# A change to a kernel

A Trainium2 kernel in raw Bass. Each change is traced through the code before it is run; then its result is given, and at the end why.

## The inputs

From the reference program:

~~~python
D_MODEL = 1024
BATCH = 1
SEQ = 256
DEPTH = 1
NORM_EPS = 1e-5
GLA_HEADS = 4
GLA_DK = 128
GLA_DV = 256
GLA_GATE_RANK = 16
GLA_TAU = 16.0
GLA_CHUNK = 64
SWA_Q_HEADS = 16
SWA_KV_HEADS = 2
SWA_GROUP = SWA_Q_HEADS // SWA_KV_HEADS
SWA_HEAD_DIM = 64
SWA_WINDOW = 128
ROPE_THETA = 10000.0
N_EXPERTS = 32
TOP_K = 4
D_FF = D_MODEL
SWIGLU_LIMIT = 7.0
SWIGLU_ALPHA = 1.702
MOE_BLOCK = 256
SPLIT_SIZES = (
    GLA_HEADS * GLA_DK,
    GLA_HEADS * GLA_DK,
    GLA_HEADS * GLA_DV,
    GLA_HEADS * GLA_DV,
    GLA_GATE_RANK,
    SWA_Q_HEADS * SWA_HEAD_DIM,
    SWA_KV_HEADS * SWA_HEAD_DIM,
    SWA_KV_HEADS * SWA_HEAD_DIM,
    D_MODEL,
    D_MODEL,
)
D_IN = sum(SPLIT_SIZES)
kernel_name = "hybrid_gla_swa_sink_moe"
_drawn_inputs = setup_inputs
def setup_inputs(seed: int = 0) -> dict:
    key = jax.random.key(seed)
    ks = jax.random.split(key, 20)
    f32 = jnp.float32
    L = DEPTH
    def nrm(k, shape, scale):
        return jax.random.normal(k, shape, f32) * scale
    return {
        "x": nrm(ks[0], (BATCH, SEQ, D_MODEL), 1.0),
        "g_mix": 1.0 + nrm(ks[1], (L, D_MODEL), 0.02),
        "w_in": nrm(ks[2], (L, D_MODEL, D_IN), D_MODEL ** -0.5),
        "b_in": nrm(ks[3], (L, D_IN), 0.02),
        "w_gla_gate": nrm(ks[4], (L, GLA_GATE_RANK, GLA_HEADS * GLA_DK), GLA_GATE_RANK ** -0.5),
        "b_gla_gate": nrm(ks[5], (L, GLA_HEADS * GLA_DK), 0.5),
        "g_gla_head": 1.0 + nrm(ks[6], (L, GLA_DV), 0.02),
        "w_gla_out": nrm(ks[7], (L, GLA_HEADS * GLA_DV, D_MODEL), (GLA_HEADS * GLA_DV) ** -0.5),
        "sinks": nrm(ks[8], (L, SWA_Q_HEADS), 1.0),
        "w_swa_out": nrm(ks[9], (L, SWA_Q_HEADS * SWA_HEAD_DIM, D_MODEL), (SWA_Q_HEADS * SWA_HEAD_DIM) ** -0.5),
        "w_out": nrm(ks[10], (L, D_MODEL, D_MODEL), D_MODEL ** -0.5),
        "g_ffn": 1.0 + nrm(ks[11], (L, D_MODEL), 0.02),
        "w_router": nrm(ks[12], (L, D_MODEL, N_EXPERTS), D_MODEL ** -0.5),
        "b_router": nrm(ks[13], (L, N_EXPERTS), 0.01),
        "w_e1": nrm(ks[14], (L, N_EXPERTS, D_MODEL, 2 * D_FF), D_MODEL ** -0.5),
        "b_e1": nrm(ks[15], (L, N_EXPERTS, 2 * D_FF), 0.01),
        "w_e2": nrm(ks[16], (L, N_EXPERTS, D_FF, D_MODEL), D_FF ** -0.5),
        "b_e2": nrm(ks[17], (L, N_EXPERTS, D_MODEL), 0.01),
        "g_final": 1.0 + nrm(ks[18], (D_MODEL,), 0.02),
    }
def setup_inputs(seed=0):
    import zlib
    import numpy as np
    out = dict(_drawn_inputs(seed))
    spreads = {}
    factors = {'g_gla_head': 3.36, 'sinks': 3.502, 'b_e1': 8.0, 'b_e2': 8.0, 'g_final': 2.907}
    for name, (base, spread) in spreads.items():
        noise = np.random.default_rng([zlib.crc32(name.encode()), seed]).standard_normal(out[name].shape)
        drawn = base * np.exp(spread * noise) if base else spread * noise
        out[name] = __import__('jax').numpy.asarray(drawn.astype(out[name].dtype))
    for name, factor in factors.items():
        out[name] = (out[name] * factor).astype(out[name].dtype)
    return out
~~~

## The kernel

This version passes the check below. Parts that the changes do not touch are left out, as marked.

~~~python
from contextlib import ExitStack
import numpy as np
import concourse.bass as bass
from concourse import mybir
ALU = mybir.AluOpType
ACT = mybir.ActivationFunctionType
F32 = mybir.dt.float32
F32R = mybir.dt.float32r
BF16 = mybir.dt.bfloat16
U32 = mybir.dt.uint32
I32 = mybir.dt.int32
AX_X = mybir.AxisListType.X
P = 128
D = 1024
SEQ = 256
TT = SEQ // P
KT = D // P
EPS = 1e-5
# ... lines 19 to 30 left out
NE = 32
TOPK = 4
SLOTS = 64
PASSES = SEQ // SLOTS
LIMIT = 7.0
ALPHA = 1.702
FT = D // P
BW = 512
NSLOT = 16
SLOTW = 2048
# ... lines 41 to 44 left out
CHW = 2 * SLOTW
NCHUNK = NSLOT // 2
CH1, CH2 = 4, 2
CH = CH1 + CH2
UNROLL = 4
BY_HALF = 4
AH = BW // 2
F_ORDER = [0, 1, 4, 5, 2, 3, 6, 7]
PLACE = [6, 7, 4, 5, 0, 1, 2, 3, 8, 9, 10, 11]
HELD = len(PLACE)
# ... lines 55 to 71 left out
C_GMIX, C_BQ, C_BK, C_BGA, C_BGB, C_BGATE, C_GFFN, C_BLR = 0, 8, 12, 16, 24, 32, 36, 44
C_EPS = 45
# ... lines 74 to 84 left out
T_THR = T_IOTA + SLOTS
T_HOT = T_THR + PASSES
# ... lines 87 to 106 left out
def program(nc, x, wblk, wskv, wgate, cv, rows, brow, tab, wrout, be1, be2, gfin, wexp, out):
    with ExitStack() as ctx:
# ... lines 109 to 125 left out
        GR = EXT1[:, 0:SLOTW].rearrange("p (i d) -> p i d", i=TT)
        X = EXT1[:, SLOTW:CHW].rearrange("p (i d) -> p i d", i=TT)
        SQ = EXT2[:, 0:SLOTW].rearrange("p (i d) -> p i d", i=TT)
        SQR = EXT2[:, SLOTW:CHW].rearrange("p (i d) -> p i d", i=TT)
        MX = sb("MX", [P, 4 * D])
# ... lines 131 to 140 left out
        BRW = sb("BRW", [P, 2, BW])
# ... lines 142 to 144 left out
        BE1 = sb("BE1", [3 * NE, 2 * D], BF16)
# ... lines 146 to 157 left out
        def col(c, n=1, p=P):
            return CV[0:p, c:c + n]
        def small(a, n):
            return SM[:, a:a + n]
        S_SS, S_VAR, S_SD, S_RS = small(0, 2), small(2, 2), small(4, 2), small(6, 2)
        S_MX = [small(10 + 4 * b, 4) for b in range(2)]
        S_NM = [small(18 + 4 * b, 4) for b in range(2)]
        S_SUM = [small(26 + 4 * b, 4) for b in range(2)]
# ... lines 166 to 169 left out
        S_GS, S_GVAR, S_GSD, S_GRS = (TAB[:, T_COS + 8 * n:T_COS + 8 * n + 8] for n in range(4))
# ... lines 171 to 180 left out
        S_SQ, S_PRE = small(66, 4), small(70, 1)
        DEAD = TAB[:, T_ONE:T_IOTA]
        IDX = [DEAD[:, 608 + 8 * i:616 + 8 * i].bitcast(U32) for i in range(TT)]
        NBI = DEAD[:, 624:625].bitcast(I32)
# ... lines 185 to 199 left out
        AT = DEAD[:, 0:BW]
        OH = AT[:, 0:TT * TOPK * NE].rearrange("p (i k e) -> p i k e", i=TT, k=TOPK)
        OG = OH
        LGP = AT[:, 0:SEQ]
        LG = AT[:, 256:256 + TT * NE].rearrange("p (i e) -> p i e", i=TT)
        BIG = AT[:, 320:320 + TT * NE].rearrange("p (i e) -> p i e", i=TT)
        MK = AT[:, 384:384 + TT * NE // 2].bitcast(BF16).rearrange("p (i e) -> p i e", i=TT)
        SGM = [AT[:, h * AH:(h + 1) * AH] for h in range(2)]
        SELG = AT[:, AH:2 * AH].rearrange("p (i r c) -> p i r c", i=TT, r=2)
        SEL = DEAD[:, BW:BW + SLOTS].bitcast(BF16).rearrange("p (i c) -> p i c", i=TT)
        SELE = DEAD[0:3 * NE, BW + SLOTS:BW + SLOTS + SLOTS // 2].bitcast(BF16)
        END0, END1 = (ring[:, PLACE[c] * CHW:(PLACE[c] + 1) * CHW] for c in range(2))
        GF = END0[:, 0:D]
        XG = END0[:, D:3 * D].rearrange("p (i d) -> p i d", i=TT)
        OUTB = END1[:, 0:2 * D].rearrange("p (i d) -> p i d", i=TT)
        BE1R = HTf[0:NE, :]
        BE2R = HTf[NE:2 * NE, 0:D].rearrange("p (g w) -> p g w", g=2)
        BE2 = BRW[0:3 * NE, :, SEQ:2 * SEQ].bitcast(BF16)
        SELT = BRW[:, 0, 0:SEQ]
        GLU = BRW[:, 1, 0:AH]
        LIN = ROW[:, R_HEAD:R_HEAD + AH]
        XP = [MX[:, n * D:(n + 1) * D].bitcast(BF16).rearrange("p (i d) -> p i d", i=TT) for n in range(3)]
        XTf, Y = MX[:, 3 * D:3 * D + BW], MX[:, 3 * D + BW:4 * D]
        XT = XTf.rearrange("p (k c) -> p k c", k=KT)
        REST = [XTf, Y]
        KVf = KVRAW.rearrange("p i d -> p (i d)")
        KDf = KD.rearrange("p i d -> p (i d)")
# ... lines 227 to 232 stand in the diff
        be_in, gfin_in = sem("be_in"), sem("gfin_in")
        unit_in = [sem(f"unit_in{q}") for q in range(len(W_SLOTS))]
        hi_ready = sem("hi_ready")
        lo_v, lo_p = sem("lo_v"), sem("lo_p")
        first_used = sem("first_used")
        bias_in = [sem(f"bias_in{q}") for q in range(2)]
# ... lines 239 to 256 left out
        rsf, xg_ready, out_a = sem("rsf"), sem("xg_ready"), sem("out_a")
# ... lines 258 to 267 left out
        c3_in, c4_in = sem("c3_in"), sem("c4_in")
        half_used = sem("half_used")
        resid_done, cnt_read = sem("resid_done"), sem("cnt_read")
        chunk_used = sem("chunk_used")
        sel_ready, xg_full, xt_ready = sem("sel_ready"), sem("xg_full"), sem("xt_ready")
        u_read, glu_ready, sgm_ready, act_ready = sem("u_read"), sem("glu_ready"), sem("sgm_ready"), sem("act_ready")
        y_ready, at_full, at_ready = sem("y_ready"), sem("at_full"), [sem(f"at_ready{h}") for h in range(2)]
        selg_ready, selT_full, selT_a, selT_b = sem("selg_ready"), sem("selT_full"), sem("selT_a"), sem("selT_b")
        sele_ready, be1_ready = sem("sele_ready"), sem("be1_ready")
        xp1, rest1, xp2, xp3 = sem("xp1"), sem("rest1"), sem("xp2"), sem("xp3")
        moe_done, xf_ready, ssqf, varf, sdf, out_ready, out_done = (
            sem("moe_done"), sem("xf_ready"), sem("ssqf"), sem("varf"), sem("sdf"), sem("out_ready"), sem("out_done"))
# ... lines 280 to 319 left out
        def _(sp):
            for i in range(TT):
                sp.dma_start(X[:, i, :], x[i * P:(i + 1) * P, :]).then_inc((x_in, x_in1)[i], 16)
            def bias(n):
# ... lines 324 to 341 left out
            for u in range(NU):
# ... lines 343 to 352 left out
                if u == 6:
                    sp.dma_start(WG[0:RANK, :], wgate).then_inc(row_in, 16)
                    sp.dma_start(ROW[:], rows.partition_broadcast(P)).then_inc(row_in, 16)
# ... lines 356 to 372 left out
            def load(c, turn=0):
                s, dst = slot_of(c)
                n = turn * (UNROLL * CH) + c
                sp.wait_ge(chunk_used, n - HELD + 1)
                if n >= NE * CH - 3:
# ... lines 378 to 380 left out
                    sp.dma_start(dst[:, half:CHW], chunk_in(n)[:, half:CHW]).then_inc(rest_in, 16)
# ... lines 382 to 385 left out
                elif c % (UNROLL * CH) == UNROLL * CH - 2:
                    sp.sem_inc(c4_in, 16)
                if c % CH == CH - 1:
                    sp.sem_inc(half_in, 16)
            def load_pair(turn, p0, c):
                even, odd, dst = pair_of(c)
                sp.wait_ge(chunk_used, turn * (UNROLL * CH) + c + 1 - HELD + 1)
# ... lines 393 to 396 left out
                elif c == UNROLL * CH - 2:
                    sp.sem_inc(c4_in, 16)
                if c % CH == CH - 2:
                    sp.sem_inc(half_in, 16)
            def load_body(turn, p0):
                for c in range(0, UNROLL * CH, 2):
# ... lines 403 to 411 left out
            def refill_by_half(n):
                s, dst = slot_of(n + HELD)
                src = chunk_in(n + HELD)
                half = CHW // 2
                sp.wait_ge(half_used, n + 1)
                sp.dma_start(dst[:, 0:half], src[:, 0:half]).then_inc(slot_in[s], 16)
                sp.wait_ge(chunk_used, n + 1)
                sp.dma_start(dst[:, half:CHW], src[:, half:CHW]).then_inc(slot_in[s], 16)
            for n in range(BY_HALF):
                refill_by_half(n)
            for n in range(HELD + BY_HALF, 2 * UNROLL * CH - HELD):
                load(n)
            for c in range(HELD, 2 * HELD, 2):
                load_pair(1, UNROLL * CH // 2, c)
# ... lines 426 to 434 stand in the diff
            with sp.If(passes > 1):
                sp.wait_ge(c3_in, 16 * (NE // UNROLL))
                sp.wait_ge(c4_in, 16 * (NE // UNROLL))
                sp.wait_ge(half_in, 16 * NE)
# ... lines 439 to 445 stand in the diff
                sp.dma_start(out[i * P:(i + 1) * P, BW:D], OUTB[:, i, BW:D]).then_inc(out_done, 16)
                if i == 0:
                    sp.wait_ge(out_a, 1)
                    sp.dma_start(out[0:P, 0:BW], OUTB[:, 0, 0:BW]).then_inc(out_done, 16)
            sp.wait_ge(out_done, 2 * 16 * TT)
        @block.gpsimd
        def _(pool):
# ... lines 453 to 457 left out
            def gr_finish(u):
                n, m = (u - 14) // 2, u % 2
                part = GR[:, m, n * BW:(n + 1) * BW]
                pool.wait_ge(gr_sig, u - 13)
                nc.gpsimd.tensor_tensor(part, part, SIG[:, m * BW:(m + 1) * BW], ALU.mult).then_inc(gr_half, 1)
                pool.wait_ge(gr_half, u - 13)
                pv = part.rearrange("p (h d) -> p h d", h=2)
# ... lines 465 to 485 left out
        def _(pe):
            mm = nc.tensor.matmul
# ... lines 488 to 654 left out
            def gla_scores():
# ... lines 656 to 658 left out
                for h in range(GH):
                    w0, w1, w2 = (w[:, h * SEQ:(h + 1) * SEQ] for w in (W0, W1, W2))
# ... lines 661 to 704 left out
            def part_logits(n):
                for g in range(4):
                    k = 4 * n + g
                    pe.wait_ge(xnT_ready, k // 2 + 1)
                    last = mm(PS[g * NE:(g + 1) * NE, 4, 0:SEQ], WR[:, k, :], xnT[:, k, :], start=(n == 0), stop=(n == 1),
                              skip_group_check=True)
# ... lines 711 to 736 left out
            mm(PS[:, 4, 2 * NE:3 * NE], ones, MK[:, 1, :], start=False, stop=True).then_inc(rank_full, 1)
# ... lines 738 to 743 left out
            def gather():
                for k in range(KT):
                    for n in range(3 * TT):
                        last = mm(PS[:, 7, k * SLOTS:(k + 1) * SLOTS], XP[n // TT][:, n % TT, k * P:(k + 1) * P],
                                  SEL[:, n % TT, :], start=(n == 0), stop=(n == 3 * TT - 1))
                last.then_inc(xg_full, 1)
            def scatter(i):
                for n in range(2):
                    rows = slice(n * SLOTS, (n + 1) * SLOTS)
                    last = mm(bk(2 * i + n), SELT[rows, i * P:(i + 1) * P], Y[rows, :],
                              start=False, stop=True, skip_group_check=True)
                return last
            def both_halves(b, lhsT, rhs, start, stop):
                for g in range(2):
                    last = mm(PS[g * SLOTS:(g + 1) * SLOTS, b, :], lhsT, rhs[:, g * 512:(g + 1) * 512],
                              start=start, stop=stop)
                return last
# ... lines 761 to 764 left out
            gather()
            pe.wait_ge(be1_ready, 1)
            pe.wait_ge(be2_ready, 1)
            pe.wait_ge(cnt_read, 1)
            pe.wait_ge(xs_ready, 1)
            def activation_t(h):
# ... lines 771 to 781 stand in the diff
            def chunk(turn, n):
                s, data = slot_of(n)
                per_turn = UNROLL * CH // HELD
                halves = 1 if s in HALVED and not (turn is FIRST and n < HELD) else 0
                pe.wait_ge(slot_in[s], 16 * (turn * per_turn + n // HELD + 1 + halves))
                return data
            def final_chunk(turns, n):
                s, data = slot_of(n)
                per_turn = UNROLL * CH // HELD
# ... lines 791 to 793 left out
            def first_product(w, c, halfway=None, early=False):
                for kk in range(4):
# ... lines 796 to 798 left out
                    last = both_halves(4 + c // 2, XT[:, k, :], w[:, kk * D:(kk + 1) * D], False, k == KT - 1)
                    if early and kk == 1:
                        last.then_inc(half_used, 1)
                return last
            def expert_start(turn, j):
                e = turn * UNROLL + j
                pe.wait_ge(sele_ready, e + 1)
                pe.wait_ge(selT_a, e + 1)
# ... lines 807 to 825 stand in the diff
                pe.wait_ge(selg_ready, e + 1)
                for i in range(TT):
                    last = nc.tensor.transpose(PS[:, 4, AH + i * P:AH + (i + 1) * P], SELG[:, i], ident)
                last.then_inc(selT_full, 1)
            def expert_end(done, weights, successor=True, halves=None, early=False):
                if successor:
                    pe.wait_ge(sel_ready, done + 1)
                    gather()
                w = weights(3)
# ... lines 835 to 859 stand in the diff
                    if j < UNROLL - 1:
                        expert_end(turn * UNROLL + j + 1, lambda c: chunk(turn, j * CH + c), early=turn is FIRST and j == 0)
            def end_of_turn(turns, successor=True):
                expert_end(turns * UNROLL, lambda c: final_chunk(turns, (UNROLL - 1) * CH + c), successor, 16 * turns)
            turn_of(FIRST)
            pe.wait_ge(np_ready, 1)
            passes = pe.value_load(NBI[0:1, 0:1], min_val=1, max_val=PASSES)
            with pe.Fori(1, passes * (NE // UNROLL)) as turn:
# ... lines 868 to 879 stand in the diff
            steps = [0]
            def link(ins):
                steps[0] += 1
                ins.then_inc(act_step, 1)
                act.wait_ge(act_step, steps[0])
            def split(u):
# ... lines 886 to 888 left out
                fn(h_unit(u, True), w_unit(u), ACT.Copy).then_inc(hi_ready, 1)
            act.dma_start(TAB[:, 0:T_SWA], tab[:, 0:T_SWA]).then_inc(ident_in, 16)
            act.dma_start(CV[:], cv).then_inc(cv_in, 16)
            def preload(func):
                fn(S_PRE, TAB[:, T_ID:T_ID + 1], func).then_inc(act_step, 1)
# ... lines 894 to 896 left out
            preload(ACT.Sqrt)
            for i in range(TT):
                act.wait_ge((x_in, x_in1)[i], 16)
                fn(SQ[:, i, :], X[:, i, :], ACT.Square, accum_out=S_SS[:, i:i + 1]).then_inc(ssq0, 1)
            act.wait_ge(var0, 1)
            fn(S_SD, S_VAR, ACT.Sqrt).then_inc(sd0, 1)
            split(0)
            for a in range(4):
                act.wait_ge(ht_raw, 2 * (a + 1))
                fn(HT_R[:, 2 * a:2 * a + 2, :], HTL[:, 2 * a:2 * a + 2, :], ACT.Copy).then_inc(ht_hi, 1)
# ... lines 907 to 912 left out
            fn(LRT[0:RANK, :], PS[0:RANK, 3, 0:SEQ], ACT.Copy).then_inc(lr_ready, 1)
            def feature_major(i, dst, c, func):
                for half in range(2):
                    u = 2 * i + half
                    act.wait_ge(pj_full[u % NPJ], u // NPJ + 1)
                    for f in range(2):
                        n = 2 * half + f
                        last = fn(dst[half][:, f * SEQ:(f + 1) * SEQ], PS[:, u % NPJ, f * SEQ:(f + 1) * SEQ], func,
                                  bias=col(c + n))
                    last.then_inc(pj_free[u % NPJ], 1)
            act.wait_ge(z_full, 1)
            for h in range(GH):
                fn(TMP[:, h * SEQ:(h + 1) * SEQ], PS[:, 6 + h // 2, (h % 2) * SEQ:(h % 2 + 1) * SEQ], ACT.Identity,
                   bias=col(C_BGATE + h)).then_inc(z_ready, 1)
# ... lines 927 to 930 left out
            fn(W1, W1, ACT.Ln, bias=1.0).then_inc(gate_sp, 1)
# ... lines 932 to 934 left out
            for a in range(2):
                act.wait_ge(qt_full, a + 1)
                fn(qT[:, 2 * a:2 * a + 2, :], PS[:, 4 + a, :].rearrange("p (k t) -> p k t", k=2), ACT.Copy).then_inc(qt_cp, 1)
            split(13)
            def swa_exp(n):
# ... lines 940 to 942 left out
                for hh in range(HG):
                    fn(SS[:, q, hh, 0:ns], SS[:, q, hh, 0:ns], ACT.Exp, bias=S_NM[q][:, hh:hh + 1],
                       accum_out=S_SUM[q][:, hh:hh + 1])
                fn(S_ES[q], S_DS[q], ACT.Exp).then_inc(sw_exp, 1)
# ... lines 947 to 951 left out
            def gr_sigmoid(u):
# ... lines 953 to 956 left out
                fn(SIG[:, m * BW:(m + 1) * BW], GR[:, m, n * BW:(n + 1) * BW], ACT.Sigmoid).then_inc(gr_sig, 1)
            def block_decays():
# ... lines 959 to 962 left out
                fn(v0[:, :, P:SEQ], b0[:, :, P:SEQ], ACT.Exp, scale=1.0 / TAU).then_inc(decay_out, 1)
                for n, w in ((2, W1), (3, W2)):
                    act.wait_ge(decay_in, n)
                    fn(w, w, ACT.Exp, scale=1.0 / TAU).then_inc(decay_out, 1)
            def near_decays():
                act.wait_ge(decay_in, 4)
                act.wait_ge(decay_out, 1)
                fn(B, TMP, ACT.Exp, scale=1.0 / TAU).then_inc(decay_out, 1)
                act.wait_ge(decay_out, 4)
                fn(TMP, TMP, ACT.Exp, scale=-1.0 / TAU).then_inc(decay_out, 1)
# ... lines 973 to 984 left out
            def high_t(dst, full, done):
                for a in range(4):
                    act.wait_ge(full, a + 1)
                    fn(dst[:, 2 * a:2 * a + 2, :], PS[:, 4 + a, :].rearrange("p (k t) -> p k t", k=2), ACT.Copy).then_inc(done, 1)
# ... lines 989 to 996 left out
            for h in range(GH):
                act.wait_ge(gla_o, h + 1)
                act.wait_ge(gla_sq, TT * h)
                for i in range(TT):
                    fn(PS[:, 3, i * GDV:(i + 1) * GDV], PS[:, 4 + h, i * GDV:(i + 1) * GDV], ACT.Square,
                       accum_out=S_GS[:, TT * h + i:TT * h + i + 1]).then_inc(gla_sq, 1)
            act.wait_ge(gla_var, 1)
            fn(S_GSD, S_GVAR, ACT.Sqrt).then_inc(gla_sd, 1)
# ... lines 1005 to 1012 left out
            for c in range(2):
                act.wait_ge(mix_ready, c + 1)
                fn(MIX2[0][:, 2 * c:2 * c + 2, :].rearrange("p k t -> p (k t)"), MIX[c], ACT.Copy).then_inc(mix_hi, 1)
            split(NU - 3)
            split(NU - 2)
            for c in range(2, 4):
                act.wait_ge(mix_ready, c + 1)
                fn(MIX2[0][:, 2 * c:2 * c + 2, :].rearrange("p k t -> p (k t)"), MIX[c], ACT.Copy).then_inc(mix_hi, 1)
# ... lines 1021 to 1024 left out
            def square(q):
                evacuated(act, 2 * NB - 4 + q)
                n, i = q // 2, q % 2
                fn(x_part(XP[0], q), x_part(X, q), ACT.Square, accum_out=S_SQ[:, 2 * i + n:2 * i + n + 1]).then_inc(ssq1, 1)
            def high(q):
                fn(x_part(XP[0], q), x_part(X, q), ACT.Copy).then_inc(xp1, 1)
            def middle(q):
                act.wait_ge(rest1, q + 1)
                fn(x_part(XP[1], q), REST[q % 2], ACT.Copy).then_inc(xp2, 1)
# ... lines 1034 to 1040 left out
            fn(S_SD, S_SS, ACT.Sqrt, scale=1.0 / D, bias=col(C_EPS)).then_inc(sd1, 1)
            middle(2 * TT - 1)
            for i in range(TT):
                act.wait_ge(top_ready, i + 1)
                fn(S_EG[i], S_V8[i][:, 0:TOPK], ACT.Exp, bias=S_NV[i], accum_out=S_ES4[i]).then_inc(eg_ready, 1)
            act.wait_ge(np_ready, 1)
            passes = act.value_load(NBI[0:1, 0:1], min_val=1, max_val=PASSES)
            with act.Fori(0, passes) as b:
                with act.Fori(0, NE) as e:
                    done = b * NE + e
                    for h in range(2):
                        part = slice(h * AH, (h + 1) * AH)
                        act.wait_ge(glu_ready, done * 2 + h + 1)
                        fn(SGM[h], GLU, ACT.Sigmoid, scale=ALPHA).then_inc(sgm_ready, 1)
                        act.wait_ge(at_full, done * 2 + h + 1)
                        if h == 0:
                            act.wait_ge(selT_full, done + 1)
                        fn(AT[:, part], bk(4 + h, AH), ACT.Copy).then_inc(at_ready[h], 1)
                        if h == 0:
# ... lines 1060 to 1083 stand in the diff
        def _(dve):
            v = nc.vector
            steps = [0]
            def link(ins):
                steps[0] += 1
                ins.then_inc(dve_step, 1)
                dve.wait_ge(dve_step, steps[0])
            def mean_eps(ssq, var, n, count_sem, count, done):
                dve.wait_ge(count_sem, count)
                v.tensor_scalar(var, ssq, 1.0 / n, EPS, ALU.mult, ALU.add).then_inc(done, 1)
# ... lines 1094 to 1096 left out
            mean_eps(S_SS, S_VAR, D, ssq0, TT, var0)
            dve.wait_ge(sd0, 1)
            link(v.reciprocal(S_RS, S_SD))
            dve.wait_ge(ident_in, 16)
            for i in range(TT):
                v.tensor_scalar(DIAG[:, i * P:(i + 1) * P], ident, S_RS[:, i:i + 1], None, ALU.mult).then_inc(diag_ready, 1)
            dve.wait_ge(cv_in, 16)
            dve.wait_ge(rsr_full, 1)
            link(v.tensor_copy(RSR, PS[:, 3, 0:SEQ]))
            for a in range(4):
                dve.wait_ge(xt_full, a + 1)
                for k in range(2 * a, 2 * a + 2):
                    v.scalar_tensor_tensor(HTL[:, k, :], PS[:, 4 + a, (k % 2) * SEQ:(k % 2 + 1) * SEQ],
                                           col(C_GMIX + k), RSR, ALU.mult, ALU.mult).then_inc(ht_raw, 1)
# ... lines 1111 to 1123 left out
            def bias_part(part, dst, raw, base, done):
                places = [dst[(base + n) % 3 * NE:((base + n) % 3 + 1) * NE] for n in range(3)]
                if part == 2:
                    v.tensor_copy(places[0], raw).then_inc(done, 1)
# ... lines 1128 to 1148 left out
            def rotate(src, dst, n, i, done):
# ... lines 1150 to 1162 left out
                last.then_inc(done, 1)
                dve.wait_ge(done, i + 1)
# ... lines 1165 to 1237 left out
            v.tensor_copy(KTT[:].rearrange("p g t -> p (g t)"), bk(3)).then_inc(kt_ready, 1)
# ... lines 1239 to 1310 left out
            def rest_t(pair, full, done):
                dve.wait_ge(full, 4)
                for a in range(4):
# ... lines 1314 to 1318 left out
                    v.tensor_tensor(pair[1][:, 2 * a:2 * a + 2, :], PS[:, 4 + a, :].rearrange("p (k t) -> p k t", k=2), hi,
                                    ALU.subtract).then_inc(done, 1)
# ... lines 1321 to 1356 left out
            for i in (13, 14):
                for half in range(2):
# ... lines 1359 to 1361 left out
                    v.tensor_tensor(MIX[c], bk(u % NPJ), MIX[c], ALU.mult).then_inc(pj_free[u % NPJ], 1)
# ... lines 1363 to 1375 left out
            for i in (15, 16):
                for half in range(2):
# ... lines 1378 to 1380 left out
                    v.tensor_tensor(GB[c], bk(u % NPJ), GB[c], ALU.mult).then_inc(pj_free[u % NPJ], 1)
                    evacuated(dve, u)
                    v.tensor_tensor(MIX[c], MIX[c], GB[c], ALU.add).then_inc(mix_ready, 1)
# ... lines 1384 to 1392 left out
            v.memset(SELT[0:SLOTS, :], 0.0).then_inc(selT_a, 1)
            v.memset(SELT[SLOTS:P, :], 0.0).then_inc(selT_b, 1)
            gffn = col(C_GFFN, KT)
            for i in (17, 18):
                for m in range(TT):
# ... lines 1398 to 1400 left out
                    v.tensor_tensor(xs, bk(u % NPJ), xs, ALU.add).then_inc(pj_free[u % NPJ], 1)
# ... lines 1402 to 1406 left out
            v.tensor_reduce(S_SS, S_SQ.rearrange("p (i n) -> p i n", i=TT), AX_X, ALU.add).then_inc(var1, 1)
# ... lines 1408 to 1431 left out
            v.tensor_reduce(MK, OH.rearrange("p i k e -> p i e k"), AX_X, ALU.max).then_inc(mask_ready, 1)
            dve.wait_ge(mask_ready, 1)
            v.tensor_scalar(BIG, MK, -1e6, 1e6, ALU.mult, ALU.add)
            link(v.tensor_copy(S_RP[:, :, 1:2], left))
            link(v.tensor_tensor(S_RP[:, :, 2:3], left, S_RP[:, :, 1:2], ALU.subtract))
            dve.wait_ge(rank_full, 1)
            link(v.tensor_tensor(RK[:, :, 0:NE], BIG, PS[:, 4, 0:TT * NE].rearrange("p (i e) -> p i e", i=TT), ALU.add))
            x_bank = PS[:, 7, :].rearrange("p (k c) -> p k c", k=KT)
            def scale_bank(b):
                return PS[:, b, 0:SLOTS].unsqueeze(1).broadcast_to([P, KT, SLOTS])
            iota = TAB[:, T_IOTA:T_IOTA + SLOTS].unsqueeze(1).broadcast_to([P, TT, SLOTS])
            iota2 = TAB[:, T_IOTA:T_IOTA + SLOTS].unsqueeze(1).unsqueeze(1).broadcast_to([P, TT, 2, SLOTS])
            def spread(a):
                return a.broadcast_to([P, a.shape[1], SLOTS])
            def spread2(a):
                return a.unsqueeze(3).broadcast_to([P, TT, 2, SLOTS])
            def hot(a):
                return TAB[0:3 * NE, a].broadcast_to([3 * NE, SLOTS])
# ... lines 1450 to 1452 left out
            v.tensor_copy(SELE, hot(slice(T_HOT, T_HOT + 1))).then_inc(sele_ready, 1)
            v.tensor_reduce(S_CNT, PS[:, 4, 2 * NE:3 * NE], AX_X, ALU.max).then_inc(cnt_read, 1)
            dve.wait_ge(xp3, 2 * TT)
            dve.wait_ge(rsb_full, 1)
            v.tensor_tensor(XT, scale_bank(5), spread(gffn.unsqueeze(2)), ALU.mult).then_inc(xs_ready, 1)
# ... lines 1458 to 1464 stand in the diff
            link(last)
            dve.wait_ge(cnt_read, 1)
            link(v.tensor_scalar(S_CMP, TAB[:, T_THR:T_THR + PASSES], S_CNT, None, ALU.is_lt))
            link(v.tensor_reduce(S_NP, S_CMP, AX_X, ALU.add))
            v.tensor_copy(NBI[:], S_NP).then_inc(np_ready, 1)
            dve.wait_ge(eg_ready, TT)
            for i in range(TT):
                last = v.reciprocal(S_RG[i], S_ES4[i])
            link(last)
            for i in range(TT):
                last = v.tensor_scalar(S_GT[i], S_EG[i], S_RG[i], None, ALU.mult)
            link(last)
            gates = SM[:, 44:44 + 4 * TT].rearrange("p (i k) -> p i k", i=TT)
            link(v.tensor_tensor(OG, OH, gates.unsqueeze(3).broadcast_to(top), ALU.mult))
            link(v.tensor_reduce(GT_, OG.rearrange("p i k e -> p i e k"), AX_X, ALU.add))
            v.memset(LIN, 0.0).then_inc(act_ready, 1)
            dve.wait_ge(np_ready, 1)
            passes = dve.value_load(NBI[0:1, 0:1], min_val=1, max_val=PASSES)
            with dve.Fori(0, passes) as b:
                with dve.Fori(0, NE) as e:
                    done = b * NE + e
# ... lines 1486 to 1492 stand in the diff
                        n = done * 2 + h + 1
                        dve.wait_ge(chunk_used, done * CH + 2 * (h + 1))
                        dve.wait_ge(act_ready, n)
                        v.tensor_scalar(GLU, PS[:, 4 + h, 0:AH], LIMIT, None, ALU.min).then_inc(glu_ready, 1)
                        v.tensor_scalar(LIN, PS[:, 4 + h, AH:BW], -LIMIT, LIMIT, ALU.max, ALU.min).then_inc(u_read, 1)
                        dve.wait_ge(glu_ready, n)
                        dve.wait_ge(u_read, n)
                        v.scalar_tensor_tensor(LIN, LIN, 1.0, GLU, ALU.add, ALU.mult).then_inc(lin_ready, 1)
# ... lines 1501 to 1503 left out
                        if h == 0:
                            dve.wait_ge(selT_full, done + 1)
                            dve.wait_ge(scattered, done + 1)
                            dve.wait_ge(at_ready[0], done + 1)
                            v.tensor_copy(SELT[SLOTS:P, :], PS[SLOTS:P, 4, AH:AH + SEQ]).then_inc(selT_b, 1)
                    dve.wait_ge(xg_full, done + 2)
                    v.tensor_tensor(XT, x_bank, spread(gffn.unsqueeze(2)), ALU.mult).then_inc(xs_ready, 1)
# ... lines 1511 to 1532 stand in the diff
    from concourse.bass_utils import run_bass_kernel_spmd
    f = {k: np.asarray(a) for k, a in inputs.items()}
    x = f["x"].reshape(SEQ, D)
    w_in, b_in = f["w_in"][0], f["b_in"][0]
    at = {}
# ... lines 1538 to 1542 left out
    def units(w):
        return w.reshape(2, KH, P, -1).transpose(0, 2, 1, 3).reshape(2, P, -1)
# ... lines 1545 to 1551 left out
    def feature_columns(a):
        return a.reshape(-1, P).T
# ... lines 1554 to 1556 left out
    for c, a in ((C_GMIX, f["g_mix"][0]), (C_BQ, b_in[at["gq"]:at["gq"] + 512]), (C_BK, b_in[at["gk"]:at["gk"] + 512]),
                 (C_BGA, b_in[at["ga"]:at["ga"] + D]), (C_BGB, b_in[at["gb"]:at["gb"] + D]),
                 (C_BGATE, f["b_gla_gate"][0]), (C_GFFN, f["g_ffn"][0])):
        cv[:, c:c + a.size // P] = feature_columns(a)
    cv[:, C_EPS] = EPS
    brow = np.zeros((len(BIAS_ROWS), BW), np.float32)
    for n, name in enumerate(BIAS_ROWS):
        if name == "skv":
            brow[n, 0:KVW] = b_in[s0:s0 + KVW]
            brow[n, KVW:SKVW] = b_in[lr0:lr0 + RANK]
        else:
            c = at[name[:2]] + int(name[2]) * BW
            brow[n] = b_in[c:c + BW]
# ... lines 1570 to 1576 stand in the diff
        "wskv": units(np.concatenate([w_in[:, s0:s0 + KVW], w_in[:, lr0:lr0 + RANK]], axis=1)),
        "wgate": f["w_gla_gate"][0],
        "cv": cv,
        "rows": rows,
        "brow": brow,
        "tab": tables(),
        "wrout": f["w_router"][0].reshape(KT, P, NE).transpose(1, 0, 2),
        "be1": f["b_e1"][0].reshape(NE, 2, 2, AH, 2).transpose(0, 2, 1, 4, 3).reshape(NE, 2 * D),
        "be2": f["b_e2"][0],
        "gfin": f["g_final"][None, :],
        "wexp": np.concatenate([w1, w2], axis=1).reshape(NE * CH // 2, 2, P, CHW).transpose(0, 2, 1, 3).reshape(-1, P, 2 * CHW),
# ... lines 1588 to 1591 left out
    out = nc.dram_tensor("out", (SEQ, D), F32, kind="ExternalOutput").ap()
    program(nc, *args, out)
    res = run_bass_kernel_spmd(nc, [arrays], core_ids=[0])
    return res.results[0]["out"].reshape(1, SEQ, D)
~~~

## The check

Each version is built for the chip and then run in the instruction-level simulator with its race detector on. The run must end, and the outputs must be finite and agree with the reference within bounds. A version can fail by a data race, a semaphore race, a deadlock, NaN or inf, wrong values, a read of memory that it has not written, or a refusal by the build. The simulator fills memory that was never written with NaN and refuses most reads of bytes that still belong to an earlier tile.

## Change 1, to the kernel above

~~~diff
--- before.py
+++ after.py
@@ -227,6 +227,7 @@
         MIX = [SIG[:, 0:BW], SIG[:, BW:D], KVf, KDf]
         GB = [PTf[:, 0:BW], PTf[:, BW:D], PTf[:, D:D + BW], KTf]
         PS = ctx.enter_context(nc.psum_tensor("PS", [P, 8, 512], F32))
+        Y_BANK = [6, 5]
         def bk(b, w=512, p=P):
             return PS[0:p, b, 0:w]
         x_in, ident_in, tab_in, cv_in, row_in = sem("x_in"), sem("ident_in"), sem("tab_in"), sem("cv_in"), sem("row_in")
@@ -426,9 +427,9 @@
             last = NE // UNROLL - 1
             with sp.Fori(2, last) as i:
                 load_body(i, i * (UNROLL * CH // 2))
-            for c in range(0, UNROLL * CH - CH, 2):
+            for c in range(0, CH, 2):
                 load_pair(last, last * (UNROLL * CH // 2), c)
-            for c in range(UNROLL * CH - CH, UNROLL * CH):
+            for c in range(CH, UNROLL * CH):
                 load(c, last)
             sp.wait_ge(np_ready, 1)
             passes = sp.value_load(NBI[0:1, 0:1], min_val=1, max_val=PASSES)
@@ -439,7 +440,7 @@
                 with sp.Fori(1, passes) as b:
                     with sp.Fori(0, NE // UNROLL) as i:
                         load_body(b * (NE // UNROLL) + i, i * (UNROLL * CH // 2))
-            sp.wait_ge(y_ready, passes * NE)
+            sp.wait_ge(y_ready, passes * (2 * NE))
             sp.dma_start(GF, gfin.partition_broadcast(P)).then_inc(gfin_in, 16)
             for i in range(TT):
                 sp.wait_ge(out_ready, i + 1)
@@ -771,11 +772,24 @@
                 for q in range(2):
                     last = nc.tensor.transpose(PS[:, 4 + h, q * P:(q + 1) * P], LIN[:, q * P:(q + 1) * P], ident)
                 last.then_inc(at_full, 1)
-            def second(w, places):
+            def second(w, c, places):
                 for n in places:
                     f = F_ORDER[n]
                     o = (2 * (f % 4) + f // 4) * SLOTS
-                    last = both_halves(6, AT[:, o:o + SLOTS], w[:, n % 4 * D:(n % 4 + 1) * D], False, n == FT - 1)
+                    for g in range(2):
+                        last = mm(PS[g * SLOTS:(g + 1) * SLOTS, Y_BANK[c], 0:AH], AT[:, o:o + SLOTS],
+                                  w[:, (2 * n + g) * AH:(2 * n + g + 1) * AH], start=False, stop=(n == FT - 1))
+                return last
+            def second_bias(c):
+                for g in range(2):
+                    last = mm(PS[g * SLOTS:(g + 1) * SLOTS, Y_BANK[c], 0:AH], SELE, BE2[:, g, c * AH:(c + 1) * AH],
+                              start=True, stop=False)
+                return last
+            def scatter_part(i, c):
+                for n in range(2):
+                    rows = slice(n * SLOTS, (n + 1) * SLOTS)
+                    last = mm(PS[:, 2 * i + n, c * AH:(c + 1) * AH], SELT[rows, i * P:(i + 1) * P],
+                              Y[rows, c * AH:(c + 1) * AH], start=False, stop=True, skip_group_check=True)
                 return last
             FIRST = 0
             HALVED = [place(n) for n in range(BY_HALF)]
@@ -807,19 +821,17 @@
                 pe.wait_ge(selT_b, e + 1)
                 if not (turn is FIRST and j == 0):
                     pe.wait_ge(xt_ready, e + 1)
-                for h in range(2):
-                    both_halves(4 + h, SELE, BE1[:, h * D:(h + 1) * D], True, False)
+                both_halves(4, SELE, BE1[:, 0:D], True, False)
                 if turn is FIRST and j == 0:
                     pe.wait_ge(xt_ready, 1)
                 early = turn is FIRST and j == 0
                 last = first_product(chunk(turn, j * CH + 0), 0, early=early)
-                pe.wait_ge(y_ready, e + 1)
-                for g in range(2):
-                    last = mm(PS[g * SLOTS:(g + 1) * SLOTS, 6, :], SELE, BE2[:, g, :], start=True, stop=False)
-                last.then_inc(chunk_used, 1)
+                pe.wait_ge(y_ready, 2 * e + 2)
+                second_bias(0).then_inc(chunk_used, 1)
                 scatter(0)
                 first_product(chunk(turn, j * CH + 1), 1, early=early).then_inc(chunk_used, 1)
                 scatter(1).then_inc(scattered, 1)
+                both_halves(5, SELE, BE1[:, D:2 * D], True, False)
                 first_product(chunk(turn, j * CH + 2), 2, early=early).then_inc(chunk_used, 1)
                 pe.wait_ge(act_ready, 2 * e + 2)
                 activation_t(0)
@@ -835,25 +847,32 @@
                 first_product(w, 3, (lambda: pe.wait_ge(c3_in, halves)) if halves is not None else None, early).then_inc(chunk_used, 1)
                 w = weights(CH1)
                 pe.wait_ge(at_ready[0], done)
-                last = second(w, range(2))
+                last = second(w, 0, range(4))
                 if not successor:
                     last.then_inc(rsb_full, 1)
                 pe.wait_ge(act_ready, 2 * done + 1)
                 activation_t(1)
-                if halves is not None:
-                    pe.wait_ge(c4_in, halves)
-                second(w, range(2, 4)).then_inc(chunk_used, 1)
                 if successor:
                     pe.wait_ge(selT_a, done + 1)
                     pe.wait_ge(selT_b, done + 1)
                     gather_scale(4)
+                if halves is not None:
+                    pe.wait_ge(c4_in, halves)
+                pe.wait_ge(at_ready[1], done)
+                second_bias(1)
+                second(w, 0, range(4, FT)).then_inc(chunk_used, 1)
                 w = weights(CH1 + 1)
-                pe.wait_ge(at_ready[1], done)
-                last = second(w, range(4, 6))
+                last = second(w, 1, range(4))
                 if not successor:
                     last.then_inc(xg_full, 1)
+                    pe.wait_ge(selT_a, done + 1)
+                    pe.wait_ge(selT_b, done + 1)
+                    pe.wait_ge(y_ready, 2 * done + 1)
+                    for i in range(TT):
+                        last = scatter_part(i, 0)
+                    last.then_inc(moe_done, 1)
                 pe.wait_ge(half_in, 16 * done)
-                second(w, range(6, FT)).then_inc(chunk_used, 1)
+                second(w, 1, range(4, FT)).then_inc(chunk_used, 1)
             def turn_of(turn):
                 for j in range(UNROLL):
                     expert_start(turn, j)
@@ -868,12 +887,11 @@
                 end_of_turn(turn)
                 turn_of(turn)
             end_of_turn(passes * (NE // UNROLL), successor=False)
-            total = passes * NE
-            pe.wait_ge(y_ready, total + 1)
-            pe.wait_ge(selT_a, total + 1)
-            pe.wait_ge(selT_b, total + 1)
+            pe.wait_ge(y_ready, passes * (2 * NE) + 2)
             for i in range(TT):
-                scatter(i).then_inc(moe_done, 1)
+                pe.wait_ge(ssqf, i + 1)
+                pe.wait_ge(xg_ready, i + 1)
+                scatter_part(i, 1).then_inc(moe_done, 1)
         @block.scalar
         def _(act):
             fn = nc.scalar.activation
@@ -1060,24 +1078,22 @@
                             act.wait_ge(scattered, done + 1)
                             fn(SELT[0:SLOTS, :], PS[0:SLOTS, 4, AH:AH + SEQ], ACT.Copy).then_inc(selT_a, 1)
             preload(ACT.Sqrt)
-            def squares(i):
-                act.wait_ge(moe_done, i + 1)
-                for n in range(2):
-                    fn(OUTB[:, i, n * BW:(n + 1) * BW], bk(2 * i + n), ACT.Square,
-                       accum_out=S_SQ[:, 2 * i + n:2 * i + n + 1]).then_inc(ssqf, 1)
-            def root(i):
-                act.wait_ge(varf, i + 1)
-                fn(S_SD[:, i:i + 1], S_VAR[:, i:i + 1], ACT.Sqrt).then_inc(sdf, 1)
+            def squares(i, c):
+                act.wait_ge(moe_done, 1 + c * (i + 1))
+                fn(OUTB[:, i, c * BW:(c + 1) * BW].rearrange("p (n w) -> p n w", n=2),
+                   PS[:, 2 * i:2 * i + 2, c * AH:(c + 1) * AH], ACT.Square,
+                   accum_out=S_SQ[:, 2 * i + c:2 * i + c + 1]).then_inc(ssqf, 1)
             def first_half(i):
-                act.wait_ge(rsf, i + 1)
-                act.wait_ge(xg_ready, 2 * i + 1)
+                act.wait_ge(rsf, 1)
+                act.wait_ge(xg_ready, TT + i + 1)
                 fn(OUTB[:, i, 0:BW], XG[:, i, 0:BW], ACT.Copy, scale=S_RS[:, i:i + 1]).then_inc(out_a, 1)
-            squares(0)
-            root(0)
-            squares(1)
-            first_half(0)
-            root(1)
-            first_half(1)
+            for c in range(2):
+                for i in range(TT):
+                    squares(i, c)
+            act.wait_ge(varf, 1)
+            fn(S_SD, S_SS, ACT.Sqrt, scale=1.0 / D, bias=col(C_EPS)).then_inc(sdf, 1)
+            for i in range(TT):
+                first_half(i)
             act.wait_ge(out_a, TT)
             act.dma_start(out[P:2 * P, 0:BW], OUTB[:, 1, 0:BW]).then_inc(out_done, 16)
         @block.vector
@@ -1458,7 +1474,8 @@
             dve.wait_ge(xs_ready, 1)
             dve.wait_ge(xg_full, 1)
             v.tensor_tensor(XT, x_bank, XT, ALU.mult).then_inc(xt_ready, 1)
-            v.memset(Y, 0.0).then_inc(y_ready, 1)
+            for c in range(2):
+                v.memset(Y[:, c * AH:(c + 1) * AH], 0.0).then_inc(y_ready, 1)
             v.memset(RK[:, :, PASSES * NE:PASSES * NE + 1], 1e6)
             for b in range(1, PASSES):
                 last = v.tensor_scalar(RK[:, :, b * NE:(b + 1) * NE], RK[:, :, 0:NE], float(-b * SLOTS), None, ALU.add)
@@ -1486,7 +1503,6 @@
                     dve.wait_ge(chunk_used, done * CH + 1)
                     v.tensor_tensor(SEL, iota, spread(RK[:, :, bass.ds(done + 1, 1)]), ALU.is_equal).then_inc(sel_ready, 1)
                     v.tensor_tensor(SELG, iota2, spread2(RK[:, :, bass.ds(done, 1)]), ALU.is_equal).then_inc(selg_raw, 1)
-                    v.tensor_copy(SELE, hot(bass.ds(T_HOT + (e + 1) % NE, 1))).then_inc(sele_ready, 1)
                     dve.wait_ge(selg_raw, done + 1)
                     v.tensor_tensor(SELG, SELG, spread2(GT_[:, :, bass.ds(e, 1)]), ALU.mult).then_inc(selg_ready, 1)
                     for h in range(2):
@@ -1511,22 +1527,26 @@
                     dve.wait_ge(xs_ready, done + 2)
                     dve.wait_ge(rsb_full, done + 2)
                     v.tensor_tensor(XT, scale_bank(4), XT, ALU.mult).then_inc(xt_ready, 1)
-                    dve.wait_ge(chunk_used, done * CH + CH)
-                    v.tensor_copy(Y, bk(6)).then_inc(y_ready, 1)
+                    for c in range(2):
+                        dve.wait_ge(chunk_used, done * CH + CH1 + 1 + c)
+                        v.tensor_copy(Y[:, c * AH:(c + 1) * AH], PS[:, Y_BANK[c], 0:AH]).then_inc(y_ready, 1)
+                        if c == 0:
+                            v.tensor_copy(SELE, hot(bass.ds(T_HOT + (e + 1) % NE, 1))).then_inc(sele_ready, 1)
             dve.wait_ge(gfin_in, 16)
+            def part(a, c):
+                return a.rearrange("p (n c w) -> p c n w", n=2, c=2)[:, c]
+            for c in range(2):
+                for i in range(TT):
+                    dve.wait_ge(moe_done, 1 + c * (i + 1))
+                    dve.wait_ge(ssqf, 2 * c + i + 1)
+                    v.tensor_tensor(part(XG[:, i, :], c), PS[:, 2 * i:2 * i + 2, c * AH:(c + 1) * AH], part(GF, c),
+                                    ALU.mult).then_inc(xg_ready, 1)
+            v.tensor_reduce(S_SS, S_SQ.rearrange("p (i n) -> p i n", i=TT), AX_X, ALU.add).then_inc(varf, 1)
+            dve.wait_ge(sdf, 1)
+            v.reciprocal(S_RS, S_SD).then_inc(rsf, 1)
+            dve.wait_ge(rsf, 1)
+            dve.wait_ge(xg_ready, 2 * TT)
             for i in range(TT):
-                dve.wait_ge(moe_done, i + 1)
-                for n in range(2):
-                    dve.wait_ge(ssqf, 2 * i + max(n, i) + 1)
-                    if n == 1 - i:
-                        link(v.tensor_tensor(S_SS[:, i:i + 1], S_SQ[:, 2 * i:2 * i + 1], S_SQ[:, 2 * i + 1:2 * i + 2], ALU.add))
-                        v.tensor_scalar(S_VAR[:, i:i + 1], S_SS[:, i:i + 1], 1.0 / D, EPS, ALU.mult, ALU.add).then_inc(varf, 1)
-                    v.tensor_tensor(XG[:, i, n * BW:(n + 1) * BW], bk(2 * i + n), GF[:, n * BW:(n + 1) * BW],
-                                    ALU.mult).then_inc(xg_ready, 1)
-                dve.wait_ge(sdf, i + 1)
-                v.reciprocal(S_RS[:, i:i + 1], S_SD[:, i:i + 1]).then_inc(rsf, 1)
-                dve.wait_ge(rsf, i + 1)
-                dve.wait_ge(xg_ready, 2 * i + 2)
                 v.tensor_scalar(OUTB[:, i, BW:D], XG[:, i, BW:D], S_RS[:, i:i + 1], None, ALU.mult).then_inc(out_ready, 1)
 def kernel(**inputs):
     import concourse.bacc as bacc
@@ -1570,7 +1590,7 @@
     sinks = f["sinks"][0].reshape(QH // HG, 2, 2).transpose(0, 2, 1).reshape(-1)
     rows = np.concatenate([sinks, f["g_gla_head"][0], f["b_router"][0]])[None, :]
     w1 = f["w_e1"][0].reshape(NE, 2, 4, P, 2, 2, AH, 2).transpose(0, 5, 1, 3, 2, 4, 7, 6).reshape(NE, CH1, P, CHW)
-    w2 = f["w_e2"][0].reshape(NE, FT, P, D)[:, F_ORDER].reshape(NE, CH2, 4, P, D).transpose(0, 1, 3, 2, 4).reshape(NE, CH2, P, CHW)
+    w2 = f["w_e2"][0].reshape(NE, FT, P, 2, CH2, AH)[:, F_ORDER].transpose(0, 4, 2, 1, 3, 5).reshape(NE, CH2, P, CHW)
     arrays = {
         "x": x,
         "wblk": np.concatenate([units(columns(n)) for n in BLOCKS if n != "skv"]),
~~~

### Trace

1. Hunks in order.
- `Y_BANK = [6, 5]`.
- SP last turn: pairs for c 0..5, singles for c 6..23.
- SP's `y_ready` wait is doubled.
- `second` works by column half c; `second_bias` and `scatter_part` are new.
- `expert_start`: the BE1 bias for bank 5 moves after `scatter(1)`; the `y_ready` count is 2e+2.
- `expert_end`: chunk 4 yields Y columns 0:256 of each half (bank 6), chunk 5 the others (bank 5); `gather_scale(4)` moves earlier; the last expert gets an early scatter.
- PE tail, ACT tail and DVE tail: work goes by c over `moe_done`, `ssqf`, `xg_ready`, `varf`, `sdf`, `rsf`.
- DVE: two Y memsets, the SELE write moved, Y copied in halves.
- Host: `w2` re-laid.

2. Weight layout. `reshape(NE, FT, P, 2, CH2, AH)` splits column d as g*512 + c*256 + w. After the transpose, chunk c holds (P, n, g, w), 8*2*256 = 4096 = CHW. `second` reads `w[:, (2 * n + g) * AH:...]`: n=0,g=0 gives 0:256, n=7,g=1 gives 3840:4096. `BE2[:, g, c*AH:(c+1)*AH]` has BE2 as [96, 2, 512], the same column. Y[g*64+slot, c*256+w] then means column g*512+c*256+w, which `scatter_part` sends to bank 2i+g at c*256. This agrees with `scatter`.

3. AT order. Places n=0..3 are f=0,1,4,5 with o = 0,128,64,192: AT half 0. Places 4..7 are f=2,3,6,7, o = 256,384,320,448: half 1. `second(w, 0, range(4))` follows `at_ready[0]`; everything after `pe.wait_ge(at_ready[1], done)` may use both. Does anything overwrite half 0 before chunk 5 reads it? SGM[0] of the next expert needs `glu_ready`, behind DVE's wait on `chunk_used` at the next expert's chunk 2. SELG (half 1) needs the next expert's first chunk. Both close.

4. Bank 5 over one expert. BE1 and products 2, 3 end at chunk_used 6*done+4. DVE then reads GLU and LIN, and `act_ready` 2*done+1 (PE's done) precedes `activation_t(1)`. ACT copies `bk(5, AH)` and signals `at_ready[1]`; only then does `second_bias(1)` write with start=True. The start clears bits of bank 5, and no partial sum is open there, since product 3 has stopped. Bank 6's open group is elsewhere. The Trainium skill's PSUM page says `first_mm` clears the output's 2 KiB bank on the written quadrants: g=0 takes quadrants 0, 1 and g=1 takes 2, 3, so neither clears the other. The next expert's `both_halves(5, ...)` follows `y_ready` 2e+2.

5. y_ready. The memsets give 2, each expert 2 more, all from DVE. Expert 0 waits 2, expert 1 waits 4, expert 31 waits 64; the end waits 66 for one pass. The last expert's early scatter waits 2*32+1 = 65, the first Y half. SP waits 64, meaning expert 30 is finished. END0 uses PLACE[0], held last by chunk 180 (expert 30, chunk 0); expert 31 uses n%12 = 6..11. GF therefore lands in a free slot. END1's last user is chunk 181, also finished.

6. Y overwrite. DVE writes Y[:, 0:256] at chunk_used 6*done+5, after both scatters of this expert. Bank 6 is complete by then, because `second(w, 0, range(4, FT))` carries that increment. Y[:, 256:512] waits 6*done+6. PE's final scatter of c=0 reads columns disjoint from that write.

7. SELE. Could DVE replace SELE while PE still needs it? Uses are BE1 for bank 4, `second_bias(0)`, BE1 for bank 5 and `second_bias(1)`. The last is issued before the matmul that carries chunk_used 6*done+5. The TensorE page says matmuls start and complete in program order, so all four are over. The new value's `sele_ready` reaches e+1 for expert e: 1 at the start, 2 after expert 0.

8. Bank 4. `gather_scale(4)` moves before the second half of chunk 4. Its readers of old data are ACT's AT copy (`at_ready[0]`), and the SELT copies (`selT_a`, `selT_b` done+1), all awaited. Those two signals arise in the h=0 part, before `act_ready` for h=1, so no cycle. DVE's later read is ordered by `rsb_full`, and PE's next write by `xt_ready`.

9. Last expert, possible deadlock. DVE needs `xg_full` done+2 and `rsb_full` before the first Y half. PE gives `rsb_full` on places 0..3 of chunk 4 and `xg_full` on places 0..3 of chunk 5, both before its wait on y_ready 65. DVE then needs only chunk_used +5, already given. No cycle. DVE's leftover XT product reads banks 4 and 7, which PE no longer writes; PE's `at_ready[1]` wait puts ACT's bank 4 reads earlier.

10. Chunk halves. `c4_in` guards columns 2048: of chunk 4, and places 4..7 begin at 8*256 = 2048. `half_in` guards the same place in chunk 5. Both waits stand before those places. In the last turn, chunks 6..17 now go singly; `load` increments `half_in` at c=11 and 17, as `load_pair` did at 10 and 16. c=22, 23 take the same path as before. n = 168+c gives each chunk a wait for its own slot, one chunk earlier than the pair's wait for an even c and equal to it for an odd c. The body of slot 378-385 is partly left out.

11. Final scatter against readers. moe_done is 1 after both c=0 scatters, 2 and 3 after (0,1) and (1,1). ACT waits 1, 1, 2, 3; ssqf becomes 1..4 in that order. DVE waits ssqf 1, 2, 3, 4, so it touches banks 2i, 2i+1 after ACT. Could PE's `scatter_part(0, 1)` collide with reads of columns 0:256 of banks 0, 1? It waits ssqf 1 and xg_ready 1, which are exactly those two reads; i=1 waits 2 and 2. ACT's (0,1) read needs moe_done 2, which implies DVE's (0,0) read is over. No collision.

12. Cycle there? DVE's xg (0,0) needs gfin_in (y_ready 64), moe_done 1, ssqf 1. Its second Y half needs chunk_used +6, for which PE waits only on `half_in`. PE's tail waits follow. None closes a loop.

13. Operands. ACT's Square reads [P,2,256] from two adjacent PSUM banks; the Advanced Engine page says a single instruction may read several banks. The output view has the same shape. The accumulator sums along the free dims into S_SQ[2i+c]. DVE's multiply has one PSUM input. `part` yields [P, n, w] with stride 512, matching bank 2i+n.

14. Normalisation. The reduce over S_SQ follows ssqf 4; Sqrt takes scale 1/D and bias EPS from CV, loaded at the start. S_RS is read after `rsf` 1. `first_half(i)` reads XG columns 0:512, needing c=0 and c=1: xg_ready TT+i+1 is 3 and 4, the (i,1) writes. OUTB columns are rewritten after all squares, through ssqf 4. DVE reads XG after xg_ready 4. out_a and out_done counts remain 2 and 64.

15. No fault was found. The riskiest access is `scatter_part(i, 1)` into banks whose other half ACT and DVE are reading; `pe.wait_ge(ssqf, i + 1)` with `pe.wait_ge(xg_ready, i + 1)` closes it. What remains is the accumulator over a two-bank view and the unseen loader lines. The forecast is a pass.

Verdict before the run: it passes the check (chance of passing: 88 in 100).

### Result

The version passed the check. It also gave the right result on a Trainium2 chip.

## Why change 1 passed

A near version failed with a data race:

~~~text
PsumBankConflict: PSUM bank conflict (core 0): PE WRITE(PS) and the earlier DVE READ(PS) both use PSUM bank 0, partitions 0-31, and nothing orders them: the earlier instruction is DVE instruction #856 and engine PE is only synchronized with DVE instructions through #855.
Prior Instruction I-5075 : DVE TensorTensor wait:S[ssqf]>=1 out=[dt.float32@ring_set+25600:[[32768, 128], [512, 2], [1, 256]]] in=[dt.float32@PS_set:[[4096, 128], [512, 2], [1, 256]], dt.float32@ring_set+24576:[[32768, 128], [512, 2], [1, 256]]] op=AluOpType.mult  update:S[xg_ready]++1
[cut]
~~~

From that version to this one:

~~~diff
--- before.py
+++ after.py
@@ -890,4 +890,6 @@
             pe.wait_ge(y_ready, passes * (2 * NE) + 2)
             for i in range(TT):
+                pe.wait_ge(ssqf, i + 1)
+                pe.wait_ge(xg_ready, i + 1)
                 scatter_part(i, 1).then_inc(moe_done, 1)
         @block.scalar
~~~

The easiest place to break was the end of the last expert. `scatter_part(i, 1)` writes columns 256:512 of banks 2i and 2i+1, while ACT squares and DVE multiplies columns 0:256 of the same banks. Disjoint columns do not help: the Trainium skill's PSUM page says that two engines on one bank and quadrant collide whatever columns they use.

The two waits before it, `pe.wait_ge(ssqf, i + 1)` and `pe.wait_ge(xg_ready, i + 1)`, keep it right. ACT signals `ssqf` in the order (0,0), (1,0), so i+1 means that bank pair i has been squared. DVE's `xg_ready` follows the same order.

The near version lacks only these lines. Its message names PE's write to bank 0 against DVE's `TensorTensor` that waits `ssqf` >= 1, reads two banks in 256 columns and adds to `xg_ready`: the (0, c=0) multiply. PE was synchronized with DVE only through #855. That is likely the last Y copy, since `pe.wait_ge(y_ready, passes * (2 * NE) + 2)` covers no later DVE work. The message does not name ACT's read, but it was equally unguarded there. In the other direction, `moe_done` counts 2 and 3 order the c=1 reads after their writes.

The trace in hindsight. The forecast was right, and step 11 decided it with the real pair and both waits. Step 3 says "chunk_used at the next expert's chunk 2"; the wait for h=0 is `done * CH + 2`, met by that expert's chunk 1, counted from zero as elsewhere in the trace. AT half 0 is still safe. Step 12 says "PE waits only on `half_in`"; before chunk 5's increment the last expert also waits `selT_a`, `selT_b` and `y_ready` 2*done+1, the last met by the first Y half, so there is still no cycle. Step 10 rests partly on left-out loader lines. The result settles that doubt and the accumulator over two banks, in the simulator and by the chip's right result.

To carry over. When output columns are split so that a matmul writes one half of a PSUM bank while other engines read the other half, check that PE waits for every such reader of that bank, because disjoint columns do not prevent a collision.
